# A change to a kernel

A Trainium2 kernel in raw Bass. Each change is traced through the code before it is run; then its result is given, and at the end why.

## The inputs

From the reference program:

~~~python
D_MODEL = 1024
BATCH = 1
SEQ = 256
DEPTH = 2
BRANCH_W = 512
N_BRANCH = 3
GM_GROUPS = 4
GM_GROUP_W = BRANCH_W // GM_GROUPS
GM_CHUNK = 128
RET_HEADS = 4
RET_HD = BRANCH_W // RET_HEADS
RET_CHUNK = 128
ROPE_BASE = 10000.0
GDN_HEADS = 4
GDN_HD = BRANCH_W // GDN_HEADS
GDN_CHUNK = 64
CONV_K = 3
EPS = 1e-6
IN_SPLITS = (BRANCH_W,) * 3 + (BRANCH_W,) * 4 + (BRANCH_W,) * 4 + (GDN_HEADS,) * 4
IN_COLS = sum(IN_SPLITS)
IN_OFFSETS = tuple(int(o) for o in np.cumsum(IN_SPLITS)[:-1])
F32 = jnp.float32
N_HYB = (DEPTH + 1) // 2
N_REC = DEPTH // 2
NORM_EPS = 1e-6
CONV_K_2 = 4
D_FF = 2816
D_SSM = D_MODEL
SSM_HEAD_DIM = 64
SSM_HEADS = D_SSM // SSM_HEAD_DIM
SSM_GROUPS = 2
SSM_STATE = 128
SSM_CONV_DIM = D_SSM + 2 * SSM_GROUPS * SSM_STATE
SSD_CHUNK = 128
FOX_HEAD_DIM = 128
FOX_HEADS = 8
D_FOX = FOX_HEADS * FOX_HEAD_DIM
Q_BLOCK = 128
HYB_IN = D_SSM + SSM_CONV_DIM + SSM_HEADS + 3 * D_FOX + FOX_HEADS
D_RNN = D_MODEL
RNN_BLOCKS = 8
RG_LRU_C = 8.0
def setup_inputs(seed=0):
    out = dict(first_inputs(seed))
    for name, value in second_inputs(seed + 1).items():
        if name != "x":
            out[name + "_2"] = value
    return out
def setup_inputs(seed=0):
    import zlib
    import numpy as np
    out = dict(_drawn_inputs(seed))
    spreads = {}
    factors = {'gm_ln_b': 6.426, 'rec_b_a_2': 30.761, 'rec_b_x_2': 8.0}
    for name, (base, spread) in spreads.items():
        noise = np.random.default_rng([zlib.crc32(name.encode()), seed]).standard_normal(out[name].shape)
        drawn = base * np.exp(spread * noise) if base else spread * noise
        out[name] = __import__('jax').numpy.asarray(drawn.astype(out[name].dtype))
    for name, factor in factors.items():
        out[name] = (out[name] * factor).astype(out[name].dtype)
    return out
~~~

## The kernel

This version passes the check below. Parts that the changes do not touch are left out, as marked.

~~~python
from contextlib import ExitStack
import concourse.bass as bass
from concourse import mybir
import numpy as np
F32 = mybir.dt.float32
F32R = mybir.dt.float32r
I32 = mybir.dt.int32
ALU = mybir.AluOpType
ACT = mybir.ActivationFunctionType
AX = mybir.AxisListType
P = 128
S = 256
M = S // P
D = 1024
DEPTH = 2
BW = 512
NH = 4
HD = 128
# ... lines 19 to 180 left out
    def wait(self, name, k=1):
        self.seen[name] = self.seen.get(name, 0) + k
        self.eng.wait_ge(self.sems[name], self.seen[name])
    def sig(self, ins, name):
        ins.then_inc(self.sems[name], 1)
        self.wait(name)
    def step(self, ins):
        self.sig(ins, self.own)
# ... lines 189 to 191 left out
        self.evacs = {"evac_act": 0, "evac_dve": 0}
        self.history = []
def program(nc, x_in, weights, params, wide, token_mix, gate_mix, const, dist, out):
    NU = weights.shape[0]
    with ExitStack() as ctx:
# ... lines 197 to 214 left out
        sem = {n: ctx.enter_context(nc.semaphore(n)) for n in SEMS}
# ... lines 216 to 234 left out
        ps = ctx.enter_context(nc.psum_tensor("ps", [P, 4, 512], F32))
        C = {n: cst[:, i * P:(i + 1) * P] for i, n in enumerate(CONST_NAMES)}
# ... lines 237 to 241 left out
        ident = C["ident"]
        def V(off, n=1024):
            return arena[:, off:off + n]
# ... lines 245 to 248 left out
        def spar(name):
            return par[:, SP[name][0]:SP[name][1]]
# ... lines 251 to 280 left out
        EGL = sm[:, 176:208]
        EGS = sm[:, 208:224]
# ... lines 283 to 312 left out
        DELTA_BLOCKS = [(v[:, 0:512], v[:, 512:1024], ACT.Copy) for v in (DELTA_Z, RET_Q, RET_K, RET_V)]
        DELTA_BLOCKS += [RET_Z + (ACT.Silu,)]
        DELTA_BLOCKS += [(v[:, 0:512], v[:, 512:1024], f)
                         for v, f in ((MLP_U, ACT.Gelu), (MLP_V, ACT.Gelu), (MLP_Z, ACT.Silu))]
        def column_halves(v, f):
            return [(v[:, o:o + 512], v[:, D + o:D + o + 512], f) for o in (0, 512)]
# ... lines 319 to 324 stand in the diff
        def fox_probs_t(h):
            return V(13056 + 384 * (h % 2), 384)
# ... lines 327 to 332 left out
        MERGED_AT = 12
        EARLY = range(X_AT // 2)
        LATE = range(X_AT // 2, KF // 2)
        GROUPS_BEFORE_HYB = DEPTH * 18 + 15 + 8
# ... lines 337 to 342 left out
        def _(pe):
# ... lines 344 to 405 left out
            def gemm(rows_, widths, evacs, chunk0=0, between=None, after=2, head=False, tail=None,
                     first_at=(7, 8), early=None, inside=None):
                units_done = 0
                for b, (w, by) in enumerate(zip(widths, evacs)):
                    by_tile_first = head and b == 0
# ... lines 411 to 414 left out
                    chs, units = chunk0, []
# ... lines 416 to 418 left out
                    by_tile = 2 if last_block else len(units) if head and b == 0 else 0
                    plain = units[:len(units) - by_tile]
                    for u, chs in enumerate(plain):
                        slot = st.used % SPLIT_SLOTS
                        pe.wait_ge(sem["split_low"], st.used + 1)
                        for i, ch in enumerate(chs):
                            for m in range(M):
# ... lines 426 to 433 stand in the diff
                            between()
                    if last_block:
                        tile_after_tile(pair, w, units[-2:], not plain, True, tail, 1, "tile_done", early)
                    elif by_tile:
                        tile_after_tile(pair, w, units, True, True,
                                        second_tile(chunk0, first_at) if first_at else second_x_tile, 0,
                                        second_free=st.history[-2] if st.block >= 2 else None)
                    st.evacs[by] += 1
                    st.history.append((by, st.evacs[by]))
                    st.block += 1
            def second_tile(dst, first_at):
                def between(n):
                    if n in first_at:
                        c.wait("x_ready")
                        tile_groups(1, dst, 2 - len(first_at) + first_at.index(n))
                return between
# ... lines 450 to 457 left out
            def first_tile(dst):
                def between(n):
                    if n in (5, 6):
                        c.wait("x_ready")
                        tile_groups(0, dst, n - 5)
# ... lines 463 to 514 left out
            def gdn(l):
                gemm(D, (512,) * 3, ("evac_act",) * 3, head=True, first_at=(4,) if l else None)
                small_gemm(16)
                c.wait("small_read")
                for t in range(3):
                    pe.wait_ge(sem["evac_act"], st.evacs["evac_act"] - 2 + t)
                    if t == 2:
                        c.wait("conv_read")
# ... lines 523 to 528 left out
                    last.then_inc(sem["conv_tr"], 1)
# ... lines 530 to 532 left out
                c.wait("conv_read", 2)
# ... lines 534 to 625 left out
                inverse, turned, term = paired(X4), paired(XT4), paired(T4)
# ... lines 627 to 728 left out
            def merge_out(l):
                gemm(D, (512,) * 2, ("evac_act",) * 2)
                gmlp(l)
                gemm(D, (512,), ("evac_act",))
# ... lines 733 to 735 left out
                gemm(D, (512,), ("evac_act",))
                merged = V(0, 2048).rearrange("p (m d) -> p m d", m=M)
                def merged_half(b):
                    def between():
                        c.wait("y_ready")
                        transpose_groups(merged, (2 * b, 2 * b + 1), MERGED_AT)
                    return between
                for n in range(3):
# ... lines 744 to 752 stand in the diff
                for j, w in enumerate(FF_WIDTHS):
                    gemm(D, (w, w), ("evac_act", "evac_dve"), chunk0=X_AT, head=j == 0)
                    if j:
                        pe.wait_ge(sem["evac_dve"], st.evacs["evac_dve"] - 1)
                        transpose_groups(hid, [g for g in EARLY if g // 2 == j - 1], 0)
                def late():
                    pe.wait_ge(sem["evac_dve"], hidden_done)
                    transpose_groups(hid, LATE, 0)
                hidden_done = st.evacs["evac_dve"]
# ... lines 762 to 783 stand in the diff
                c.wait("conv_act")
                for m in range(M):
                    for k in range(8):
                        last = pe.transpose(ps[:, 2 * m + k // 4, (k % 4) * P:(k % 4 + 1) * P],
                                            cv[:, k, m * P:(m + 1) * P], ident)
# ... lines 789 to 792 left out
                for m in range(M):
                    o = 24 * m
                    pe.matmul(ps[:, 0, o:o + 24], C["up128"], SG[:, 24 * m:24 * m + 24], start=True, stop=(m == 0))
# ... lines 796 to 808 stand in the diff
                        n = S - jm * P
# ... lines 810 to 816 stand in the diff
                    if h >= 2:
                        c.wait("ssd_decay")
# ... lines 819 to 825 stand in the diff
                c.wait("ssd_decay", 2)
                for t in range(2):
                    src = (FOX_Q, FOX_K)[t].rearrange("p (m d) -> p m d", m=M)
                    for g in range(4):
# ... lines 830 to 833 left out
                        for j in range(2):
                            for m in range(M):
# ... lines 836 to 842 stand in the diff
                pe.wait_ge(sem["evac_act"], st.evacs["evac_act"])
                for h in range(10):
                    if h < 8:
# ... lines 846 to 848 left out
                        for m in range(M):
                            n = (m + 1) * P
                            pe.matmul(ps[:, b, m * S:m * S + n], qT[:, h, m * P:(m + 1) * P], kT[:, h, 0:n],
                                      start=True, stop=False)
                            last = pe.matmul(ps[:, b, m * S:m * S + n],
# ... lines 854 to 863 left out
                        transpose_groups(HYB_O.rearrange("p (m d) -> p m d", m=M), (0, 1), 0)
                    if h >= 2:
# ... lines 866 to 879 stand in the diff
                for b in range(2):
# ... lines 881 to 887 stand in the diff
                    for i in range(4):
                        k = 4 * u + i
# ... lines 890 to 895 stand in the diff
                        c.wait("y_ready")
                        transpose_groups(V(8192, 2048).rearrange("p (m d) -> p m d", m=M), range(4), 8)
# ... lines 898 to 917 left out
            def fox_values(h, v):
                pe.wait_ge(sem["probs_t_read"], h + 1)
                if h >= 1:
                    c.wait("fox_read")
# ... lines 922 to 926 left out
            def recurrent():
# ... lines 928 to 930 left out
                def turned(src, i, done):
                    for g in (2 * i, 2 * i + 1):
                        for j in range(2):
                            for m in range(M):
                                last = pe.transpose(ps[:, g, (2 * j + m) * P:(2 * j + m + 1) * P],
                                                    src[:, m, (2 * g + j) * P:(2 * g + j + 1) * P], ident)
                        if done == "xr_turned" or g % 2:
                            last.then_inc(sem[done], 1)
                def linear(i, t):
                    wt = V(11776 + 1024 * t).rearrange("p (n k) -> p n k", n=8)
                    for n in range(4 * i, 4 * i + 4):
                        last = pe.matmul(ps[:, n // 2, (n % 2) * S:(n % 2 + 1) * S], wt[:, n, :], xT[:, n, :],
                                         start=True, stop=True)
                    last.then_inc(sem["lin_done"], 1)
                def first_turned():
# ... lines 946 to 952 stand in the diff
                prepare(2)
                pe.wait_ge(sem["evac_act"], st.evacs["evac_act"])
                turned(xr, 1, "xr_turned")
# ... lines 956 to 958 left out
                c.wait("conv_read", 2)
                linear(1, 0)
                prepare(3)
                gate_block = st.evacs["evac_act"]
# ... lines 963 to 965 left out
                pe.wait_ge(sem["evac_act"], gate_block)
                turned(gt, 0, "gt_done")
# ... lines 968 to 974 left out
                    pe.wait_ge(sem["evac_act"], gate_block + 1)
                    turned(gt, 1, "gt_done")
                half_rows_out(second_gate)
            def half_rows_out(between):
                pairs = [(st.block + b) % 2 for b in range(2)]
# ... lines 980 to 1024 left out
        def _(act):
            c = Counter(act, sem, "act_step")
            st = Stream()
            def pump(to):
                while st.split < min(to, NU):
                    u = st.split
                    slot = u % SPLIT_SLOTS
                    act.wait_ge(weight_landed[slot], 16 * (u // SPLIT_SLOTS + 1))
                    act.activation(wh[:, slot, :], raw[:, slot, :], ACT.Copy).then_inc(sem["split_high"], 1)
                    st.split += 1
            def gemm(rows_, widths, evacs, read=None, ahead=3):
                for i, (w, by) in enumerate(zip(widths, evacs)):
                    st.used += len(units_of(rows_, w))
                    pump(st.used + 2)
                    if by == "evac_act":
                        act.wait_ge(sem["unit_used"], st.used)
                        read(i, 2 * (st.block % 2), w).then_inc(sem["evac_act"], 1)
                    st.evacs[by] += 1
                    st.block += 1
                pump(st.used + ahead)
            prepared, plan = [0], []
            def plan_blocks(blocks):
                prepared[0] = 0
                plan[:] = blocks
            def prepare(n):
                before = prepared[0] // 4
                prepared[0] += n
                st.used += prepared[0] // 4 - before
                pump(st.used + 2)
                if prepared[0] // KD > before // 2:
                    first, second, f = plan[before // 2]
                    act.wait_ge(sem["unit_used"], st.used - (prepared[0] // 4) % 2)
                    pair = 2 * (st.block % 2)
                    c.step(act.activation(first, pg[:, pair, :], f, scale=RS[:, 0:1]))
                    act.activation(second, pg[:, pair + 1, :], f, scale=RS[:, 1:2])\
                       .then_inc(sem["evac_act"], 1)
                    st.evacs["evac_act"] += 1
                    st.block += 1
            made = [0]
            def split_groups(gs, dst, gain=None):
                for g in gs:
                    bank = bank_of(made[0])
                    made[0] += 1
                    c.wait("tr_done")
                    if gain is None:
                        last = act.activation(hTh[:, dst + 2 * g:dst + 2 * g + 2, :],
                                              ps[:, bank, :].rearrange("p (k s) -> p k s", k=2), ACT.Copy)
                    else:
                        for j in range(2):
                            k = 2 * g + j
                            last = act.activation(hTh[:, dst + k, :], ps[:, bank, j * S:(j + 1) * S], ACT.Copy,
                                                  scale=gain(k))
                    last.then_inc(sem["tr_high"], 1)
# ... lines 1078 to 1104 left out
            def read_pair(dst, pair, f, w=512):
                c.step(act.activation(dst[:, 0, :], pg[:, pair, 0:w], f, scale=RS[:, 0:1]))
                return act.activation(dst[:, 1, :], pg[:, pair + 1, 0:w], f, scale=RS[:, 1:2])
            def tiles(ap):
                return ap.rearrange("p (m d) -> p m d", m=M)
            def gdn():
                def read(i, pair, w):
                    d3 = rawp[i].rearrange("p (m d) -> p m d", m=M)
                    return read_pair(d3, pair, ACT.Copy)
# ... lines 1114 to 1121 left out
                act.activation(SPL, SPL, ACT.Ln, bias=1.0).then_inc(sem["gate_exp"], 1)
                act.activation(LAM, E8, ACT.Ln, bias=1.0).then_inc(sem["lam_ready"], 1)
                for t in range(3):
                    c.wait("conv_read")
                    act.activation(cvp[t], cvp[t], ACT.Silu).then_inc(sem["conv_act"], 1)
# ... lines 1127 to 1145 left out
                for t, dst in enumerate((qnT, knT)):
                    c.wait("feat_tr")
                    c.step(act.activation(dst[:, 0:512], ps[:, 2 * t, :], ACT.Copy))
                    act.activation(dst[:, 512:1024], ps[:, 2 * t + 1, :], ACT.Copy).then_inc(sem["feat_read"], 1)
# ... lines 1150 to 1155 left out
                act.activation(X_, Lm, ACT.Exp, scale=-1.0).then_inc(sem["decay_ready"], 1)
                act.activation(LT, XT_, ACT.Exp, scale=-1.0).then_inc(sem["decay_ready"], 1)
# ... lines 1158 to 1167 left out
                for d in range(2):
                    act.activation(LT[:, 512 * d:512 * d + 512], ps[:, 2 + d, :], ACT.Copy).then_inc(sem["low_t_read"], 1)
# ... lines 1170 to 1172 left out
                act.activation(DELTA_Z, DELTA_Z, ACT.Silu).then_inc(sem["delta_z_ready"], 1)
# ... lines 1174 to 1178 left out
                for t in range(1, 4):
                    c.wait("qs_done")
                    for h in range(NH):
                        last = act.activation(OT[:, h * P:(h + 1) * P], ps[:, 1, h * P:(h + 1) * P], ACT.Copy,
                                              scale=EGS[:, 4 * t + h:4 * t + h + 1])
                    last.then_inc(sem["ot_ready"], 1)
                    if t < 3:
                        for d in range(2):
                            m, r = scan_chunk(t, d)
                            for h in range(NH):
                                j = 4 * d + h
                                e = 8 * (2 * m + r) + j
                                last = act.activation(STATE[:, j * P:(j + 1) * P], STATE[:, j * P:(j + 1) * P], ACT.Copy,
                                                      scale=EGL[:, e:e + 1])
# ... lines 1193 to 1197 left out
            def retention():
                prepare(PREPARE_AFTER_SCAN)
                for t, dst in enumerate((V(3072), V(2048))):
                    c.wait("feat_tr")
                    scale = 1.0 if t == 0 else HD ** -0.5
# ... lines 1203 to 1208 left out
            def merge_out():
                def read_gates(n, first=0):
                    def read(i, pair, w):
                        g = V(2048 + 2048 * (n % 2), 2048).rearrange("p (m d) -> p m d", m=M)
                        o = 512 * (first + i)
                        return read_pair(g[:, :, o:o + 512], pair, ACT.Sigmoid)
# ... lines 1215 to 1223 left out
                act.wait_ge(sem["evac_dve"], first_used)
# ... lines 1225 to 1276 left out
            def tile_split(m, gain, dst, b):
                for g in (2 * b, 2 * b + 1):
# ... lines 1279 to 1281 left out
                    for j in range(2):
                        k = 2 * g + j
                        last = act.activation(hTh[:, dst + k, tile(m)], ps[:, bank, j * P:(j + 1) * P], ACT.Copy,
                                              scale=gain(k))
# ... lines 1286 to 1338 left out
            def rec_lambda():
                c.step(act.activation(E8, rp("lam"), ACT.Abs))
                c.step(act.activation(E8, E8, ACT.Exp, scale=-1.0))
                act.activation(LAM, E8, ACT.Ln, bias=1.0).then_inc(sem["lam_ready"], 1)
            def ffn(aside=None):
                hid = V(0, 2 * FF).rearrange("p (m f) -> p m f", m=M)
                at_ = 0
                for j, w in enumerate(FF_WIDTHS):
                    gemm(D, (w, w), ("evac_act", "evac_dve"),
                         lambda i, pair, w: read_pair(hid[:, :, at_:at_ + w], pair, ACT.Silu, w))
                    at_ += w
                    if j:
                        split_groups([g for g in EARLY if g // 2 == j - 1], 0)
                if aside:
                    aside()
# ... lines 1354 to 1368 stand in the diff
                xs = V(8192, 2048)
                for b in range(4):
                    last = act.activation(xs[:, 512 * b:512 * b + 512], ps[:, b, :], ACT.Copy)
# ... lines 1372 to 1378 stand in the diff
                    c.wait("row_done")
                    if h >= 2:
                        c.wait("ssd_done")
                    E = V(6144 + 512 * (h % 2), 384)
                    act.activation(E[:, 0:S], ps[:, h % 2, 0:S], ACT.Relu, scale=-1.0, bias=SCUM[:, h:h + 1])
# ... lines 1384 to 1397 stand in the diff
                        if h >= 3:
                            c.wait("fox_done")
                        act.activation(fox_probs_t(h - 1), ps[:, 2, 0:3 * P], ACT.Copy).then_inc(sem["probs_t_read"], 1)
                    if h < 8:
                        c.wait("logits_ready")
                        pr = fox_probs(h)
                        c.step(act.activation(pr[:, 0:P], pr[:, 0:P], ACT.Exp, bias=NMAX[:, 2 * h:2 * h + 1],
# ... lines 1405 to 1421 stand in the diff
                        if (m, g) != (1, 1):
                            c.step(last)
                last.then_inc(sem["sq_done"], 1)
                pump(st.used + 5)
                transpose_split(KD, 8, lambda k: spar("norm_g")[:, k:k + 1])
                st.used += 4
                gemm_out(D)
            def recurrent():
                def read(i, pair, w):
                    return read_pair(V(0, 2048).rearrange("p (m f) -> p m f", m=M)[:, :, 512 * i:512 * i + 512], pair,
                                     ACT.Copy)
                def half(off, i):
                    return V(off + 1024 * i).rearrange("p (n s) -> p n s", n=4)
                def first_tap(g):
                    c.wait("xr_turned")
                    for k in (2 * g, 2 * g + 1):
                        last = act.activation(V(4096 + S * k, S), ps[:, g, (k % 2) * S:(k % 2 + 1) * S], ACT.Identity,
                                              scale=rp("conv")[:, 24 + k:25 + k], bias=rp("conv_b")[:, k:k + 1])
                    last.then_inc(sem["conv_first"], 1)
                def gates(i, t):
                    c.wait("lin_done")
                    for j in range(4):
                        n = 4 * i + j
                        last = act.activation(half(6144 + 2048 * t, i)[:, j, :],
                                              ps[:, n // 2, (n % 2) * S:(n % 2 + 1) * S], ACT.Sigmoid,
                                              bias=rp("b_a" if t == 0 else "b_x")[:, n:n + 1])
# ... lines 1448 to 1455 left out
                def root(i):
                    c.wait("u_sqrt")
                    a2 = V(10240 + 1024 * i)
                    act.activation(a2, a2, ACT.Sqrt, scale=-1.0).then_inc(sem["h_ready"], 1)
                def high(i):
                    c.wait("rec_out")
                    at = REC_OUT_AT + 4 * i
                    act.activation(hTh[:, at:at + 4, :], half(8192, i), ACT.Copy).then_inc(sem["tr_high"], 1)
# ... lines 1464 to 1523 left out
        def _(dve):
            c = Counter(dve, sem, "dve_step")
            st = Stream()
            tt, ts, stt = dve.tensor_tensor, dve.tensor_scalar, dve.scalar_tensor_tensor
            def pump(to):
                while st.split < min(to, NU):
                    u = st.split
                    slot = u % SPLIT_SLOTS
                    dve.wait_ge(sem["split_high"], u + 1)
                    tt(wl[:, slot, :], raw[:, slot, :], wh[:, slot, :], ALU.subtract)\
                        .then_inc(sem["split_low"], 1)
                    st.split += 1
            def gemm(rows_, widths, evacs, read=None, ahead=3):
                for i, (w, by) in enumerate(zip(widths, evacs)):
                    st.used += len(units_of(rows_, w))
                    pump(st.used + 2)
                    if by == "evac_dve":
                        if read is not None:
                            dve.wait_ge(sem["unit_used"], st.used)
                            last = read(i, 2 * (st.block % 2), w)
                            if last is not None:
                                c.sig(last, "evac_dve")
                    st.evacs[by] += 1
                    st.block += 1
                pump(st.used + ahead)
# ... lines 1549 to 1557 left out
            def prepare(n, ahead=2):
                before = prepared[0]
                prepared[0] += n
                st.used += prepared[0] // 4 - before // 4
                pump(st.used + ahead)
                if prepared[0] // KD > before // KD:
                    st.evacs["evac_act"] += 1
                    st.block += 1
            made = [0]
            def split_groups(gs, dst, gain=None):
# ... lines 1568 to 1610 left out
                c.sig(dve.tensor_reduce(dst, both, AX.X, ALU.add), "small_read")
# ... lines 1612 to 1639 left out
            def gdn(l):
# ... lines 1641 to 1652 left out
                for t in range(3):
                    c.wait("conv_tr")
# ... lines 1655 to 1829 left out
                dve.wait_ge(sem["evac_act"], ret_qk_read[0])
# ... lines 1831 to 1879 left out
            def gmlp_values(l):
                dve.wait_ge(sem["evac_act"], st.evacs["evac_act"])
# ... lines 1882 to 1907 left out
            def merge_out(l):
                def read_branch(n):
                    def read(i, pair, w):
                        if i == 0:
                            dve.wait_ge(sem["evac_act"], st.evacs["evac_act"])
                        g = V(2048 + 2048 * (n % 2), 2048).rearrange("p (m d) -> p m d", m=M)
                        o = slice(512 * i, 512 * i + 512)
                        dst = V(0 if n == 0 else 6144, 2048).rearrange("p (m d) -> p m d", m=M)
                        last = tt(dst[:, :, o], g[:, :, o], pg[:, pair:pair + 2, :], ALU.mult)
                        if n == 2:
                            c.sig(last, "evac_dve")
                            y = V(0, 2048).rearrange("p (m d) -> p m d", m=M)
                            tt(y[:, :, o], y[:, :, o], dst[:, :, o], ALU.add).then_inc(sem["y_ready"], 1)
                            return None
                        return last
# ... lines 1923 to 1986 left out
            def gemm_out(rows_, half, between=None):
                for i in range(2):
# ... lines 1989 to 1993 left out
                    if i == 0:
                        pump(st.used + 2)
                        dve.wait_ge(sem["wide_landed"], 16 * (DEPTH + 1 + posts[0]))
# ... lines 1997 to 2082 left out
            def rec_lambda():
                log_sigmoid(rp("lam"))
                c.step(ts(LAM, LAM, 8.0, None, ALU.mult))
            def ffn(aside=None):
                hid = V(0, 2 * FF).rearrange("p (m f) -> p m f", m=M)
                at_ = 0
                def read(i, pair, w):
                    dve.wait_ge(sem["evac_act"], st.evacs["evac_act"])
                    for m in range(M):
                        last = stt(hid[:, m, at_:at_ + w], pg[:, pair + m, 0:w], RS[:, m:m + 1], hid[:, m, at_:at_ + w],
                                   ALU.mult, ALU.mult)
                    return last
                for j, w in enumerate(FF_WIDTHS):
                    gemm(D, (w, w), ("evac_act", "evac_dve"), read)
                    at_ += w
                    if j:
                        split_groups([g for g in EARLY if g // 2 == j - 1], 0)
                if aside:
# ... lines 2101 to 2107 stand in the diff
                for m in range(M):
                    o = 24 * m
                    stt(SAB[:, o:o + 16], products[:, m, 0:16], RS[:, m:m + 1], spar("dtb"), ALU.mult, ALU.add)
                    last = stt(SAB[:, o + 16:o + 24], products[:, m, 16:24], RS[:, m:m + 1], spar("fox_b"), ALU.mult,
                               ALU.add)
                c.step(last)
                for m in range(M):
                    o = 24 * m
                    last = ts(SAB[:, o + 16:o + 24], SAB[:, o + 16:o + 24], -1.0, None, ALU.mult)
# ... lines 2117 to 2131 stand in the diff
                            last = stt(cv[:, k, sh:S], src[k][:, 0:S - sh], w[:, 12 * tap + k:12 * tap + k + 1],
                                       cv[:, k, sh:S], ALU.mult, ALU.add)
# ... lines 2134 to 2146 stand in the diff
                parts = SPLIT_CUM.rearrange("p (m n) -> p m n", m=M)
# ... lines 2148 to 2158 stand in the diff
                   over(DT, 64), ALU.mult)
                c.wait("gram_done")
                CB = V(7168, 768).rearrange("p (g s) -> p g s", g=2)
# ... lines 2162 to 2168 stand in the diff
                          over(spar("d"), 64), ALU.mult))
                xs3 = xs.rearrange("p (m f) -> p m f", m=M)
                for h in range(16):
                    c.wait("ssd_decay")
                    E = V(6144 + 512 * (h % 2), 384)
                    c.sig(tt(E, E, CB[:, h // 8, :], ALU.mult), "ssd_mask")
                    if h % 8 == 7:
# ... lines 2176 to 2184 stand in the diff
                    if h < 8:
                        c.wait("qk_done")
                        if h >= 2:
# ... lines 2188 to 2190 left out
                        tt(pr[:, 0:P], ps[:, b, 0:P], C["neg_causal"], ALU.add)
                        dve.tensor_copy(pr[:, P:2 * P], ps[:, b, S:S + P])
                        c.sig(tt(pr[:, 2 * P:3 * P], ps[:, b, S + P:2 * S], C["neg_causal"], ALU.add), "logits_read")
# ... lines 2194 to 2209 stand in the diff
                    for g in range(2):
                        o = 1024 * m + 512 * g
                        last = ts(xs[:, o:o + 512], xs[:, o:o + 512], SS4[:, 2 * m + g:2 * m + g + 1], None, ALU.mult)
                last.then_inc(sem["y_ready"], 1)
                pump(st.used + 5)
                transpose_split(KD, 8, lambda k: spar("norm_g")[:, k:k + 1])
                st.used += 4
                gemm_out(D, 1.0)
            def fox_read(h):
# ... lines 2219 to 2222 left out
                for m in range(M):
                    last = ts(o[:, m, h, :], ps[:, 3, m * P:(m + 1) * P], RSUM[:, 2 * h + m:2 * h + m + 1], None, ALU.mult)
                c.sig(last, "fox_read")
            def recurrent():
                w = rp("conv")
                xT = V(4096, 2048).rearrange("p (n s) -> p n s", n=8)
                def later_taps(g):
                    c.wait("conv_first")
                    ks = (2 * g, 2 * g + 1)
                    for tap in (2, 1, 0):
                        sh = 3 - tap
                        for k in ks:
                            last = stt(xT[:, k, sh:S], ps[:, g, (k % 2) * S:(k % 2 + 1) * S - sh],
                                       w[:, 8 * tap + k:8 * tap + k + 1], xT[:, k, sh:S], ALU.mult, ALU.add)
                        if tap:
                            c.step(last)
                    c.sig(last, "conv_read")
                def half(off, i):
                    return V(off + 1024 * i).rearrange("p (n s) -> p n s", n=4)
                def decay_input(i):
                    c.wait("r_ready")
                    tt(half(6144, i), half(6144, i), over(LAM[:, 4 * i:4 * i + 4], S), ALU.mult).then_inc(sem["a_ready"], 1)
# ... lines 2245 to 2294 left out
                dve.wait_ge(sem["wide_landed"], 16 * (DEPTH + 1 + posts[0]))
                posts[0] += 1
            dve.memset(xn[:, 0:S], 0.0).then_inc(sem["warm"], 1)
# ... lines 2298 to 2326 left out
        def _(sp):
            tokens = x_in.rearrange("a (m p) d -> p (a m) d", p=P)
            sp.dma_start(ident, const[:, 0:P]).then_inc(sem["ident_landed"], 16)
# ... lines 2330 to 2338 left out
        def _(pool):
# ... lines 2340 to 2342 left out
            for l in range(DEPTH):
# ... lines 2344 to 2348 left out
                if l == DEPTH - 1:
                    pool.wait_ge(sem["mix_done"], DEPTH)
# ... lines 2351 to 2353 left out
            c.wait("x_ready", 4 * (DEPTH - 1))
# ... lines 2355 to 2385 left out
~~~

## The check

Each version is built for the chip and then run in the instruction-level simulator with its race detector on. The run must end, and the outputs must be finite and agree with the reference within bounds. A version can fail by a data race, a semaphore race, a deadlock, NaN or inf, wrong values, a read of memory that it has not written, or a refusal by the build. The simulator fills memory that was never written with NaN and refuses most reads of bytes that still belong to an earlier tile.

## Change 1, to the kernel above

~~~diff
--- before.py
+++ after.py
@@ -319,6 +319,7 @@
         FOX_Q, FOX_K, FOX_V, REC_GATE = xn[:, :], V(2048, 2048), V(4096, 2048), V(2048, 2048)
         HYB_Z, HYB_O, HYB_KT = V(10240, 2048), V(2048, 2048), V(0, 2048)
         HYB_BLOCKS = [b for v in (FOX_Q, FOX_K, FOX_V, HYB_Z) for b in column_halves(v, ACT.Copy)]
+        HYB_BLOCKS[-1] = HYB_BLOCKS[-1][:2] + (ACT.Silu,)
         HYB_BANK = 1
         def fox_probs(h):
             return V(12288 + 384 * (h % 2), 384)
@@ -426,8 +427,8 @@
                                 last = products(pair, slot, w, i, ch, m, ch == chunk0, ch == units[-1][-1])
                             if i == len(chs) - 1:
                                 last.then_inc(sem["unit_used"], 1)
-                            if inside and units_done == inside[0] and i == inside[1]:
-                                inside[2]()
+                            if inside and (units_done, i) in inside:
+                                inside[units_done, i]()
                         st.used += 1
                         units_done += 1
                         if between and units_done == after:
@@ -744,9 +745,9 @@
                     if n == 2:
                         gemm(D, (512,) * 2, ("evac_act",) * 2)
                     gemm(BW, (512,) * 2, ("evac_dve",) * 2, chunk0=16 - 4 * n,
-                         inside=(1, 1, merged_half(0)) if n == 2 else None)
+                         inside={(1, 1): merged_half(0)} if n == 2 else None)
                 last_layer = l == DEPTH - 1
-                gemm(D, (512,) * 2, ("evac_dve",) * 2, chunk0=MERGED_AT, inside=(0, 2, merged_half(1)),
+                gemm(D, (512,) * 2, ("evac_dve",) * 2, chunk0=MERGED_AT, inside={(0, 2): merged_half(1)},
                      tail=first_tile(X_AT) if last_layer else first_tile_rest, early=None if last_layer else first_halves)
             def ffn(following=None):
                 hid = V(0, 2 * FF).rearrange("p (m f) -> p m f", m=M)
@@ -762,22 +763,28 @@
                 gemm(FF, (512,) * 2, ("evac_dve",) * 2, between=late,
                      tail=(lambda n: None) if following is None else first_tile(following))
             def hybrid():
-                gemm(D, (512,) * 3, ("evac_act",) * 3, head=True)
+                raw3 = V(0, 3072).rearrange("p (m f) -> p m f", m=M)
+                def turned(g):
+                    def between():
+                        if g % 2 == 0:
+                            pe.wait_ge(sem["evac_act"], st.evacs["evac_act"])
+                        if g == 0:
+                            c.wait("small_read")
+                        if g >= 4:
+                            c.wait("conv_read")
+                        for j in range(2):
+                            for m in range(M):
+                                last = pe.transpose(ps[:, g % 4, (2 * j + m) * P:(2 * j + m + 1) * P],
+                                                    raw3[:, m, (2 * g + j) * P:(2 * g + j + 1) * P], ident)
+                        last.then_inc(sem["conv_tr"], 1)
+                    return between
+                gemm(D, (512,), ("evac_act",), head=True)
                 small_gemm(24)
-                c.wait("small_read")
-                raw3 = V(0, 3072).rearrange("p (m f) -> p m f", m=M)
-                pe.wait_ge(sem["evac_act"], st.evacs["evac_act"])
-                for g in range(6):
-                    if g == 4:
-                        prepare(3)
-                    if g >= 4:
-                        c.wait("conv_read")
-                    for j in range(2):
-                        for m in range(M):
-                            last = pe.transpose(ps[:, g % 4, (2 * j + m) * P:(2 * j + m + 1) * P],
-                                                raw3[:, m, (2 * g + j) * P:(2 * g + j + 1) * P], ident)
-                    last.then_inc(sem["conv_tr"], 1)
-                prepare(7)
+                gemm(D, (512,) * 2, ("evac_act",) * 2, inside={(1, 1): turned(0), (1, 2): turned(1), (2, 2): turned(2),
+                                                               (3, 0): turned(3)})
+                prepare(2)
+                for g in (4, 5):
+                    turned(g)()
                 prepare(10)
                 c.wait("conv_read", 4)
                 cv = V(3072, 3072).rearrange("p (k s) -> p k s", k=12)
@@ -796,13 +803,13 @@
                     if m:
                         last = pe.matmul(ps[:, 0, o:o + 24], C["ones"], SG[:, 0:24], start=False, stop=True)
                 last.then_inc(sem["cum_done"], 1)
-                prepare(1)
+                prepare(2)
                 c.wait("cum_read")
                 for m in range(M):
                     last = pe.transpose(ps[0:CUM_ROWS, 1, m * P:(m + 1) * P],
                                         SPLIT_CUM[:, 64 * m:64 * m + CUM_ROWS], ident)
                 last.then_inc(sem["cum_t"], 1)
-                prepare(1)
+                prepare(2)
                 c.wait("cum_t_read")
                 for g in range(2):
                     for jm in range(M):
@@ -810,7 +817,7 @@
                         last = pe.matmul(ps[:, 2 + g, jm * S:jm * S + n], cv[:, 8 + g, jm * P:(jm + 1) * P],
                                          cv[:, 10 + g, jm * P:S], start=True, stop=True)
                 last.then_inc(sem["gram_done"], 1)
-                prepare(2)
+                prepare(3)
                 c.wait("cb_ready")
                 Xd = V(0, 2048).rearrange("p (m h e) -> p m h e", m=M, h=16)
                 for h in range(16):
@@ -819,7 +826,7 @@
                     last = pe.matmul(ps[:, h % 2, 0:S], select[0:CUM_ROWS, h:h + 1].broadcast_to([CUM_ROWS, P]), SCUMT,
                                      start=True, stop=True)
                     last.then_inc(sem["row_done"], 1)
-                    prepare(1)
+                    prepare(2 if h == 8 else 1)
                     if h >= 1:
                         ssd_out(h - 1, Xd)
                 ssd_out(15, Xd)
@@ -836,7 +843,7 @@
                                 last = pe.transpose(ps[:, g, (2 * j + m) * P:(2 * j + m + 1) * P],
                                                     src[:, m, (2 * g + j) * P:(2 * g + j + 1) * P], ident)
                         last.then_inc(sem["feat_tr"], 1)
-                    prepare(2)
+                    prepare(4)
                 c.wait("feat_read", 4)
                 qT, kT = V(6144, 2048).rearrange("p (h s) -> p h s", h=8), HYB_KT.rearrange("p (h s) -> p h s", h=8)
                 v = FOX_V.rearrange("p (m h e) -> p m h e", m=M, h=8)
@@ -866,14 +873,15 @@
                         fox_values(h - 2, v)
                 o3 = HYB_O.rearrange("p (m d) -> p m d", m=M)
                 transpose_groups(o3, (2,), 0)
-                c.wait("fox_read")
-                transpose_groups(o3, (3,), 0)
-                out_halves()
-            def out_halves():
+                def last_heads():
+                    c.wait("fox_read")
+                    transpose_groups(o3, (3,), 0)
+                out_halves(last_heads)
+            def out_halves(last_heads):
                 pairs = [(st.block + b) % 2 for b in range(2)]
                 for b in range(2):
                     pe.wait_ge(sem[st.history[b - 2][0]], st.history[b - 2][1])
-                    out_half(pairs[b], 0, 0, 1 if b else None)
+                    out_half(pairs[b], 0, 0, 1 if b else None, None if b else last_heads)
                 out_half(pairs[0], 1, 8, None)
                 tile_after_tile(pairs[1], 512, [list(range(8, 12)), list(range(12, 16))], False, True,
                                 first_tile(X_AT), 1, "tile_done")
@@ -881,7 +889,7 @@
                     st.evacs["evac_dve"] += 1
                     st.history.append(("evac_dve", st.evacs["evac_dve"]))
                     st.block += 1
-            def out_half(pair, half_, chunk0, turn):
+            def out_half(pair, half_, chunk0, turn, early=None):
                 for u in range(2):
                     slot = st.used % SPLIT_SLOTS
                     pe.wait_ge(sem["split_low"], st.used + 1)
@@ -890,6 +898,8 @@
                         for m in range(M):
                             last = products(pair, slot, 512, i, chunk0 + k, m, half_ == 0 and k == 0,
                                             half_ == 1 and k == KD - 1)
+                        if early and k == 1:
+                            early()
                     last.then_inc(sem["unit_used"], 1)
                     st.used += 1
                     if turn and u == turn - 1:
@@ -946,7 +956,7 @@
                     pe.wait_ge(sem["evac_act"], st.evacs["evac_act"])
                     turned(xr, 0, "xr_turned")
                 gemm(D, (512,), ("evac_act",), head=True)
-                gemm(D, (512,), ("evac_act",), inside=(0, 1, first_turned))
+                gemm(D, (512,), ("evac_act",), inside={(0, 1): first_turned})
                 pe.wait_ge(sem["mix_landed"], 16 * (DEPTH + 1))
                 c.wait("conv_read", 2)
                 linear(0, 0)
@@ -1354,15 +1364,31 @@
                 gemm_out(FF, lambda: split_groups(LATE, 0))
             def hybrid():
                 raw3 = V(0, 3072).rearrange("p (m f) -> p m f", m=M)
-                gemm(D, (512,) * 3, ("evac_act",) * 3,
-                     lambda i, pair, w: read_pair(raw3[:, :, 512 * i:512 * i + 512], pair, ACT.Copy))
-                plan_blocks(HYB_BLOCKS)
+                def read(b):
+                    return lambda i, pair, w: read_pair(raw3[:, :, 512 * b:512 * b + 512], pair, ACT.Copy)
+                def first_tap(g):
+                    c.wait("conv_tr")
+                    for k in (2 * g, 2 * g + 1):
+                        last = act.activation(V(3072 + S * k, S), ps[:, g % 4, (k % 2) * S:(k % 2 + 1) * S], ACT.Identity,
+                                              scale=spar("conv")[:, 36 + k:37 + k], bias=spar("conv_b")[:, k:k + 1])
+                    last.then_inc(sem["conv_first"], 1)
+                gemm(D, (512,), ("evac_act",), read(0))
                 c.wait("gate_abs")
                 c.step(act.activation(SEXP, SEXP, ACT.Exp, scale=-1.0))
                 c.step(act.activation(SNEGA[:, 0:16], spar("a_log"), ACT.Exp))
                 act.activation(SEXP, SEXP, ACT.Ln, bias=1.0).then_inc(sem["gate_exp"], 1)
-                for n in (3, 7, 10):
-                    prepare(n)
+                pump(st.used + 4)
+                first_tap(0)
+                first_tap(1)
+                gemm(D, (512,), ("evac_act",), read(1))
+                first_tap(2)
+                first_tap(3)
+                gemm(D, (512,), ("evac_act",), read(2))
+                plan_blocks(HYB_BLOCKS)
+                prepare(2)
+                for g in (4, 5):
+                    first_tap(g)
+                prepare(10)
                 c.wait("conv_read", 6)
                 act.activation(V(3072, 3072), V(3072, 3072), ACT.Silu).then_inc(sem["conv_act"], 1)
                 c.wait("back_tr")
@@ -1372,7 +1398,7 @@
                     if b < 3:
                         c.step(last)
                 last.then_inc(sem["back_read"], 1)
-                for n in (4, 1, 1, 2):
+                for n in (4, 2, 2, 3):
                     prepare(n)
                 c.wait("cb_ready")
                 for h in range(16):
@@ -1384,14 +1410,14 @@
                     c.step(act.activation(E[:, S:S + P], ps[:, h % 2, P:S], ACT.Relu, scale=-1.0,
                                           bias=SCUM[:, 24 + h:25 + h]))
                     act.activation(E, E, ACT.Exp, scale=-1.0).then_inc(sem["ssd_decay"], 1)
-                    prepare(1)
+                    prepare(2 if h == 8 else 1)
                 c.wait("ssd_done", 2)
                 for t, dst in enumerate((V(6144, 2048), HYB_KT)):
                     for g in range(4):
                         c.wait("feat_tr")
                         act.activation(dst[:, 512 * g:512 * g + 512], ps[:, g, :], ACT.Copy,
                                        scale=HD ** -0.5 if t == 0 else 1.0).then_inc(sem["feat_read"], 1)
-                    prepare(2)
+                    prepare(4)
                 for h in range(9):
                     if h >= 1:
                         c.wait("probs_t")
@@ -1405,17 +1431,20 @@
                                               accum_out=RSUM[:, 2 * h:2 * h + 1]))
                         act.activation(pr[:, P:3 * P], pr[:, P:3 * P], ACT.Exp, bias=NMAX[:, 2 * h + 1:2 * h + 2],
                                        accum_out=RSUM[:, 2 * h + 1:2 * h + 2]).then_inc(sem["probs_ready"], 1)
+                    if h < 7:
                         prepare(1)
                         prepare(1)
                 c.wait("fox_done", 2)
-                split_groups(range(4), 0)
+                split_groups((0, 1), 0)
                 pump(st.used + 3)
-                act.wait_ge(sem["evac_act"], st.evacs["evac_act"])
-                act.activation(HYB_Z, HYB_Z, ACT.Silu).then_inc(sem["z_ready"], 1)
-                pump(st.used + 4)
-                c.wait("o_sq")
-                for m in range(M):
-                    for g in range(2):
+                split_groups((2, 3), 0)
+                z3 = HYB_Z.rearrange("p (m d) -> p m d", m=M)
+                act.activation(z3[:, :, 0:512], z3[:, :, 0:512], ACT.Silu).then_inc(sem["z_ready"], 1)
+                prepare(2)
+                pump(st.used + 3)
+                for g in range(2):
+                    c.wait("o_sq")
+                    for m in range(M):
                         last = act.activation(V(6144, 512),
                                               xs[:, 512 * (2 * m + g):512 * (2 * m + g) + 512], ACT.Square,
                                               accum_out=SS4[:, 2 * m + g:2 * m + g + 1])
@@ -2101,7 +2130,7 @@
                     aside()
                 gemm_out(FF, 0.5, lambda: split_groups(LATE, 0))
             def hybrid():
-                gemm(D, (512,) * 3, ("evac_act",) * 3)
+                gemm(D, (512,), ("evac_act",))
                 dve.memset(SPLIT_CUM, 0.0)
                 tt(select[:, :], ident[:, 0:24], ident[:, 32:56], ALU.add)
                 products = small_sum(24)
@@ -2117,15 +2146,12 @@
                 c.step(last)
                 dve.memset(SNEGA[:, 16:24], 1.0)
                 stt(SEXP, SAB, -1.0, SAB, ALU.mult, ALU.max).then_inc(sem["gate_abs"], 1)
-                w, b = spar("conv"), spar("conv_b")
+                w = spar("conv")
                 cv = V(3072, 3072).rearrange("p (k s) -> p k s", k=12)
-                for g in range(6):
-                    c.wait("conv_tr")
+                def later_taps(g):
+                    c.wait("conv_first")
                     ks = (2 * g, 2 * g + 1)
                     src = {k: ps[:, g % 4, (k % 2) * S:(k % 2 + 1) * S] for k in ks}
-                    for k in ks:
-                        last = ts(cv[:, k, :], src[k], w[:, 36 + k:37 + k], b[:, k:k + 1], ALU.mult, ALU.add)
-                    c.step(last)
                     for tap in (2, 1, 0):
                         sh = 3 - tap
                         for k in ks:
@@ -2134,13 +2160,23 @@
                         if tap:
                             c.step(last)
                     c.sig(last, "conv_read")
-                    if g in (1, 3, 5):
-                        prepare({1: 3, 3: 7, 5: 10}[g])
+                pump(st.used + 4)
+                later_taps(0)
+                later_taps(1)
+                gemm(D, (512,), ("evac_act",))
+                later_taps(2)
+                pump(st.used + 4)
+                later_taps(3)
+                gemm(D, (512,), ("evac_act",))
+                prepare(2)
+                for g in (4, 5):
+                    later_taps(g)
                 c.wait("gate_exp")
                 c.step(stt(SEXP, SAB, 0.0, SEXP, ALU.max, ALU.add))
                 dve.tensor_copy(DT.rearrange("p (m k) -> p m k", m=M), SEXP.rearrange("p (m k) -> p m k", m=M)[:, :, 0:16])
                 c.sig(stt(SG.rearrange("p (m k) -> p m k", m=M), SEXP.rearrange("p (m k) -> p m k", m=M), -1.0,
                           times(SNEGA, M), ALU.mult, ALU.mult), "gate_g")
+                prepare(10)
                 c.wait("cum_done")
                 c.step(dve.tensor_copy(SCUM, ps[:, 0, 0:48]))
                 cum = SCUM.rearrange("p (m n) -> p m n", m=M)
@@ -2148,11 +2184,9 @@
                 c.step(dve.tensor_copy(parts[:, :, 0:24].bitcast(F32R), cum))
                 c.sig(tt(parts[:, :, 32:56], cum, parts[:, :, 0:24], ALU.subtract), "cum_read")
                 prepare(4)
-                prepare(1)
                 c.wait("cum_t")
                 c.step(dve.tensor_copy(SCUMT, ps[0:CUM_ROWS, 1, 0:S]))
                 c.sig(ts(SCUMTN, ps[0:CUM_ROWS, 1, 0:S], -1.0, None, ALU.mult), "cum_t_read")
-                prepare(1)
                 dve.wait_ge(sem["back_read"], DEPTH + 1)
                 xs = V(8192, 2048)
                 tt(V(0, 2048).rearrange("p (m h e) -> p (m h) e", m=M, h=16), xs.rearrange("p (m h e) -> p (m h) e", m=M, h=16),
@@ -2162,7 +2196,7 @@
                 tt(CB[:, :, 0:P], ps[:, 2:4, 0:P], times(C["up128"], 2), ALU.mult)
                 dve.tensor_copy(CB[:, :, P:2 * P], ps[:, 2:4, P:2 * P])
                 c.sig(tt(CB[:, :, 2 * P:3 * P], ps[:, 2:4, 2 * P:3 * P], times(C["up128"], 2), ALU.mult), "cb_ready")
-                prepare(2)
+                prepare(7)
                 c.step(tt(xs.rearrange("p (m h e) -> p m h e", m=M, h=16)[:, 0], xs.rearrange("p (m h e) -> p m h e", m=M, h=16)[:, 0],
                           over(spar("d"), 64), ALU.mult))
                 c.step(tt(xs.rearrange("p (m h e) -> p m h e", m=M, h=16)[:, 1], xs.rearrange("p (m h e) -> p m h e", m=M, h=16)[:, 1],
@@ -2176,9 +2210,9 @@
                         c.wait("ssd_done", 8)
                         o = slice(512 * (h // 8), 512 * (h // 8) + 512)
                         c.sig(tt(xs3[:, :, o], xs3[:, :, o], ps[:, 2:4, :], ALU.add), "out_read")
-                    prepare(1)
-                prepare(2)
-                prepare(2)
+                    prepare(2 if h == 8 else 1)
+                prepare(4)
+                prepare(4)
                 for h in range(10):
                     if h >= 3:
                         fox_read(h - 3)
@@ -2194,16 +2228,22 @@
                         dve.tensor_reduce(NMAX[:, 2 * h:2 * h + 1], pr[:, 0:P], AX.X, ALU.max)
                         c.step(dve.tensor_reduce(NMAX[:, 2 * h + 1:2 * h + 2], pr[:, P:3 * P], AX.X, ALU.max))
                         c.sig(ts(NMAX[:, 2 * h:2 * h + 2], NMAX[:, 2 * h:2 * h + 2], -1.0, None, ALU.mult), "logits_ready")
-                        prepare(1)
-                        prepare(1)
+                        if h < 7:
+                            prepare(1)
+                            prepare(1)
                 c.wait("probs_t", 2)
-                split_groups((0, 1), 0)
+                split_groups((0,), 0)
                 fox_read(7)
+                split_groups((1,), 0)
+                pump(st.used + 3)
                 split_groups((2, 3), 0)
+                z3 = HYB_Z.rearrange("p (m d) -> p m d", m=M)
+                c.wait("z_ready")
+                c.sig(tt(xs3[:, :, 0:512], xs3[:, :, 0:512], z3[:, :, 0:512], ALU.mult), "o_sq")
+                prepare(2)
+                dve.wait_ge(sem["evac_act"], st.evacs["evac_act"])
+                c.sig(tt(xs3[:, :, 512:D], xs3[:, :, 512:D], z3[:, :, 512:D], ALU.mult), "o_sq")
                 pump(st.used + 3)
-                c.wait("z_ready")
-                c.sig(tt(xs, xs, HYB_Z, ALU.mult), "o_sq")
-                pump(st.used + 4)
                 c.wait("sq_done")
                 rstd_of(SS4, 512)
                 for m in range(M):
~~~

### Trace

1. Hunks in order.
   - HYB_BLOCKS[-1] takes Silu.
   - gemm's `inside` becomes a dict; merge_out and recurrent calls are rewritten to match.
   - PE hybrid: one head block, small_gemm(24), then two blocks with `turned(0..3)` inside (ps banks g%4, `conv_tr`); prepare counts move.
   - PE out_halves: group 3 is transposed inside the first out_half.
   - ACT hybrid: new `first_tap`, which waits `conv_tr`, reads ps, writes V(3072+256k) and signals `conv_first`; prepare counts move; Silu is split and `o_sq` is waited twice.
   - DVE hybrid: the first tap goes, `later_taps` waits `conv_first`; prepare counts move; `o_sq` is signalled twice.

2. Dict form of `inside`. (1,1) and (0,2) carry the old positions, and recurrent keeps (0,1). For the two hybrid blocks, D=1024 gives two units of four chunks per block, and `units_done` runs 0..3. The keys (1,1), (1,2), (2,2), (3,0) are all met. It closes.

3. Are the raw columns evacuated before `turned`? At (1,1), `st.evacs` counts block 0, whose columns 0..511 are groups 0 and 1. At (2,2) it counts block 1, columns 512..1023, groups 2 and 3. After prepare(2), g=4 waits for block 2. Each even g waits and the odd g follows it on the same queue, so this closes.

4. Do prepare totals agree? ACT: 2+10+4+2+2+3+17+8+14+2 = 64. DVE: 2+10+4+7+17+8+14+2 = 64. PE printed: 2+10+2+2+3+17+8 = 44, against 3+7+10+1+1+2+16+4 = 44 before, so its unseen share is unchanged. Eight blocks of eight chunks make 64.

5. Could PE starve for a split unit? Count from the first prepared unit.
   - PE prepare(10) reaches chunk 12 and needs 3 splits; DVE's last gemm pumps `st.used + 3`.
   - DVE's delayed prepare(10) raises that to 5 before `cum_done`; PE at 16→18 needs 5.
   - At 20→23 PE needs 6, supplied by DVE prepare(4).
   - At h=8, chunks 31→33 need 9; DVE reached 28 at h=4 and pumped 9.
   
   No cycle appears.

6. ACT evacuations at the odd totals. At 12, `3 % 2` makes the wait `st.used - 1`, two units done. At 33 the wait is `st.used`, eight units. Block 3 (FOX_K's second half) lands at h=8; PE starts block 5 at chunk 40 after that evacuation, before the t=1 transposes. Block 4 lands at h=15, after the gram products have read cv 8..11 from V(5120..6144). Closed.

7. The removed `act.wait_ge(sem["evac_act"], ...)` before the Silu on z3[:, :, 0:512]. Is block 6 ordered before it? PE's b=0 pass waits for `st.history[-2]`, which is block 6, then transposes group 3 within out_half. ACT's split of group 3 waits for that `tr_done`, and the Silu follows. Block 7 gets Silu in its own evacuation; DVE waits for `evac_act` before reading it. `o_sq` is waited once per g and signalled twice, each with DVE's own wait between. The (1,1) test still names the last Square. All of these hold.

8. Tail deadlock? PE's b=1 needs block 7, which ACT evacuates after split_groups((2,3)). Group 3's transpose comes at k=1 of b=0 and needs fox_read(7), which DVE issues after group 0 alone. Unit U+2 is split by ACT's pump before the `o_sq` wait and by DVE's pump before `sq_done`. No cycle.

9. New operands: an ACT Identity read of PSUM with [P,1] scale and bias, writing fp32 to SBUF, is legal. `spar` is read after `gate_abs`, which DVE signals after using `spar("dtb")`. Bytes V(3072..6144) match the old cv tile.

10. What value does ACT's new `c.wait("conv_tr")` carry? `wait` does `self.seen[name] = self.seen.get(name, 0) + k`, and each engine builds its own Counter (`c = Counter(act, sem, "act_step")`). The semaphore is cumulative. PE's gdn increments it in `for t in range(3)` with `last.then_inc(sem["conv_tr"], 1)`, three per layer. DEPTH is 2, and both layers precede hybrid: `GROUPS_BEFORE_HYB = DEPTH * 18 + 15 + 8` and DVE's `back_read` wait of `DEPTH + 1` say so. Thus `conv_tr` stands at 6 when hybrid begins.

11. Who counted those six? DVE did: its gdn has `for t in range(3): c.wait("conv_tr")`, and the old hybrid waited on DVE, for 7..12. ACT's printed gdn loop waits for `conv_read` instead. No printed ACT line before hybrid waits for `conv_tr`; ACT lines 1114-1121 and 1127-1145 are left out. On the printed lines ACT's seen value is 0, so `first_tap(0)` waits for 1 and `first_tap(5)` for 6. All six pass at once on old increments.

12. Does another wait shield the read? Before `first_tap(0)`, ACT waits for `gate_abs`, which follows DVE's small sums and thus PE's small_gemm. PE's `turned(0)` comes later, after chunk 1 of block 1's second unit. ACT then reads ps[:,0,0:512] with nothing ordering it after those four transposes. The same holds for bank 1. For groups 2 and 3, ACT has waited only for `unit_used` of block 1, while `turned(2)` runs in block 2. PE's transposes wait for small_read and evac_act, neither of which orders them against these reads. The Trainium skill's PSUM page says a TensorE write and a ScalarE read of one bank and quadrant must be kept apart by a semaphore.

13. Other names. `conv_first` had its only printed use in recurrent, later; ACT signals six in hybrid and DVE counts six, so it stays in step. `conv_read` is waited six times by PE (1+1+4) and ACT (6). Of these three, only `conv_tr` changed its waiter.

14. Weighing: the prepare counts, splits and tail all hold. The stale `conv_tr` threshold is present on every schedule and leaves ACT's PSUM reads unordered with PE's transposes. Wrong conv values would follow, but the detector should meet the unordered pair on ps bank 0 first. The residual doubt is an unseen ACT wait in gdn. The forecast is a data race.

Verdict before the run: it fails with a data race (chance of passing: 14 in 100).

### Result

The version failed with a data race.

~~~text
PsumBankConflict: PSUM bank conflict (core 0): Activation READ(ps) and the earlier PE WRITE(ps) both use PSUM bank 4, partitions 0-31, and nothing orders them: the earlier instruction is PE instruction #4940 and engine Activation is only synchronized with PE instructions through #4902.
Prior Instruction I-5390 :  PE Matmult out=[dt.float32@ps_set+128:[[2048, 128], [1, 128]]] in=[dt.float32@cst_set:[[2176, 128], [1, 128]], dt.float32@arena_set+1536:[[14848, 128], [1, 128]]] start_tensor_calc=True stop_tensor_calc=True is_transpose=True tile_size=(128, 128) tile_position=(0, 0) 
Current Instruction I-10665 : ACT Activation wait:S[conv_tr]>=1 out=[dt.float32@arena_set+3072:[[14848, 128], [1, 256]]] in=[dt.float32@ps_set:[[2048, 128], [1, 256]], dt.float32@par_set+264:[[340, 128], [1, 1]], dt.float32@par_set+252:[[340, 128], [1, 1]], 0] func=ActivationFunctionType.Identity 
~~~

## Trying a fix

Step 11 found it: the reading Activation (I-10665) waits `conv_tr>=1`, six short. It is synchronized with PE through #4902, before transpose #4940. ACT must first count gdn's `3 * DEPTH` increments, so the six taps wait for 7 to 12; one wait in ACT's hybrid does that.

~~~diff
--- before.py
+++ after.py
@@ -1373,4 +1373,5 @@
                                               scale=spar("conv")[:, 36 + k:37 + k], bias=spar("conv_b")[:, k:k + 1])
                     last.then_inc(sem["conv_first"], 1)
+                c.wait("conv_tr", 3 * DEPTH)
                 gemm(D, (512,), ("evac_act",), read(0))
                 c.wait("gate_abs")
~~~

The added wait asks only for increments that PE made in the two gdn layers, so it cannot block. Each tap then waits for its own four transposes. `conv_first` and `conv_read` keep their six each. The taps now truly wait for PE, which needs split units: ACT and DVE have pumped past units 1 and 3 by then. The remaining risk is a later fault in the moved prepare counts or the tail. Chance of passing: 85 in 100.

The patched version passed the check.

The run confirms that the moved first tap, the prepare counts and the tail pass together in the simulator; the patched version was not run on a chip. The patch cures the fault: taps wait for 7 to 12, each for its own transposes. The extra wait for 6 concerns only increments from the gdn layers, so it gives up no part of the change.

## Why change 1 failed

The rule comes from the code: a wait on a cumulative semaphore gives order only after the increments that its threshold counts, and each engine's Counter starts empty. Before the change the Vector engine ran the first tap, and its own gdn waits had already counted the six old increments. A chip could be harmed: the Trainium skill's PSUM page says that colliding reads mostly get wrong data and that the collision raises an error, and a read ahead of the transpose takes old contents (not run).

The trace in hindsight. The forecast of a data race was right. Steps 10 to 12 decided it. The threshold in the message settles the doubt that steps 11 and 14 left about the omitted Activation lines: none of them had counted `conv_tr`. The bank number printed there is the physical one; the read is the `ps[:,0,0:512]` of step 12, by its first half. The patched version's pass agrees with the other closures, including the splits of step 5 and the tail of step 8, for the simulator only. Step 4's PE total and step 8's tail rest partly on left-out lines.

To carry over. When a wait on a cumulative semaphore moves to another engine that keeps its own counter, add up the increments made before that point and compare them with what the new waiter has counted.
